# A change to a kernel

A Trainium2 kernel in raw Bass. Each change is traced through the code before it is run; then its result is given, and at the end why.

## The inputs

From the reference program:

~~~python
D_MODEL = 1024
BATCH = 1
SEQ = 256
DEPTH = 2
CHUNK = 64
HG_HEADS = 4
HG_DK = 128
HG_W = HG_HEADS * HG_DK
RET_HEADS = 4
RET_DK = 128
RET_DV = 256
RET_QK = RET_HEADS * RET_DK
RET_V = RET_HEADS * RET_DV
ML_HEADS = 4
ML_DK = 128
ML_DV = 256
ML_QK = ML_HEADS * ML_DK
ML_V = ML_HEADS * ML_DV
CONV_W = 4
D_FF = 4 * D_MODEL
EPS = 1e-6
GATE_CAP = 15.0
ROPE_BASE = 10000.0
N_EVEN = (DEPTH + 1) // 2
N_ODD = DEPTH // 2
EVEN_IN = 4 * HG_W + 2 * RET_QK + 2 * RET_V
EVEN_OUT = HG_W + RET_V
ODD_IN = 2 * ML_QK + 2 * ML_V + 2 * ML_HEADS
DEPTH_2 = 1
N_HEADS = 8
HEAD_DIM = 128
ATTN_WIDTH = N_HEADS * HEAD_DIM
CONV_WIDTH = 1024
CONV_K = 3
MOBA_BLOCK = 256
MOBA_TOPK = 3
Q_CHUNK = 8
N_BUCKETS = 32
MAX_DISTANCE = 128
IN_WIDTHS = (ATTN_WIDTH, ATTN_WIDTH, ATTN_WIDTH, ATTN_WIDTH,
             CONV_WIDTH, CONV_WIDTH, CONV_WIDTH, CONV_WIDTH,
             D_MODEL, D_MODEL)
IN_COLS = sum(IN_WIDTHS)
IN_OFFSETS = tuple(int(o) for o in np.cumsum(IN_WIDTHS)[:-1])
def setup_inputs(seed=0):
    out = dict(first_inputs(seed))
    for name, value in second_inputs(seed + 1).items():
        if name != "x":
            out[name + "_2"] = value
    return out
def setup_inputs(seed=0):
    import zlib
    import numpy as np
    out = dict(_drawn_inputs(seed))
    spreads = {}
    factors = {'hg_lower_bound': 2.934,
     'od_conv_b': 7.458,
     'norm_g_2': 8.0,
     'rel_bias_2': 64.0,
     'w_o_attn_2': 3.774}
    for name, (base, spread) in spreads.items():
        noise = np.random.default_rng([zlib.crc32(name.encode()), seed]).standard_normal(out[name].shape)
        drawn = base * np.exp(spread * noise) if base else spread * noise
        out[name] = __import__('jax').numpy.asarray(drawn.astype(out[name].dtype))
    for name, factor in factors.items():
        out[name] = (out[name] * factor).astype(out[name].dtype)
    return out
~~~

## The kernel

This version passes the check below. Parts that the changes do not touch are left out, as marked.

~~~python
from contextlib import ExitStack
import numpy as np
import concourse.bass as bass
from concourse import mybir
F32 = mybir.dt.float32
F32R = mybir.dt.float32r
U8 = mybir.dt.uint8
ALU = mybir.AluOpType
ACT = mybir.ActivationFunctionType
AX_X = mybir.AxisListType.X
P = 128
D = 1024
SEQ = 256
KT = D // P
TT = SEQ // P
CHUNK = 64
HEADS = 4
# ... lines 18 to 20 left out
ATT_HEADS = 8
# ... lines 22 to 25 left out
UCOLS = 256
# ... lines 27 to 38 left out
LEVELS = (64, 32, 16, 8, 4, 2, 1)
R_NORM = 0
R_LOWER = 64
R_HG, R_RET = 76, 77
# ... lines 43 to 50 stand in the diff
    half = P // 2
    inv = (f32(10000.0) ** (-np.arange(half, dtype=f32) / f32(half))).astype(f32)
# ... lines 53 to 72 left out
    masks = np.zeros((P, len(LEVELS) + 1, P), f32)
    i = np.arange(P)
    for n_level, m in enumerate(LEVELS):
        same = (i[:, None] // (2 * m)) == (i[None, :] // (2 * m))
        masks[:, n_level] = same & (i[:, None] % (2 * m) < m) & (i[None, :] % (2 * m) >= m)
# ... lines 78 to 83 stand in the diff
    def cols(w, c0, n, role):
        us.extend((A, w, c0 + UCOLS * i, role, i) for i in range(n // UCOLS))
    def rows(w, n, role):
        us.extend((B, w, 2 * P * i, role, i) for i in range(n // (2 * P)))
# ... lines 88 to 92 left out
    cols("ev_w_in", 3072, 1024, "rv")
    cols("ev_w_in", 4096, 1024, "rgate")
# ... lines 95 to 102 stand in the diff
    cols("w_in", 0, 1024, "aq")
    cols("w_in", 1024, 1024, "ak")
# ... lines 105 to 107 left out
        for role, c0 in (("cc", 5120), ("cx", 6144), ("cb", 4096), ("cg", 7168)):
# ... lines 109 to 112 left out
    rows("w_o_attn", 1024, "out5")
    rows("w_out", 1024, "out6")
# ... lines 115 to 122 stand in the diff
            us.extend(("B", f"mlp_w2_{layer}", 512 * (j - 1) + 2 * P * i, f"out{2 * layer + 1}", 2 * (j - 1) + i)
                      for i in range(2))
UNITS = weight_units()
NU = len(UNITS)
A_OF = {}
# ... lines 128 to 137 left out
EVAC = {"hf": "act", "hq": "act", "hi": "act", "rq": "dve", "rk": "dve", "rv": "act", "hgate": "act",
# ... lines 139 to 141 left out
FORM = {r: "F" for r in EVAC} | {"hi": "T", "rv": "T", "mv": "T", "av": "T"}
# ... lines 143 to 146 left out
def at(role, i=0):
    return next(u for u, it in enumerate(UNITS) if it[3] == role and it[4] == i)
def last_of(role):
    return max(u for u, it in enumerate(UNITS) if it[3] == role)
def build(nc, a, out):
    ctx = ExitStack()
    with ctx:
# ... lines 154 to 163 left out
        xT = place("xT", (P, KT, SEQ), F32)
        hh = place("hh", (P, KT, SEQ), F32R)
        hl = place("hl", (P, KT, SEQ), F32R)
# ... lines 167 to 171 left out
        work = place("work", (P, KT, SEQ), F32)
# ... lines 173 to 175 left out
        masks = place("masks", (P, 8, P), U8)
        bias = place("bias", (P, ATT_HEADS, SEQ), F32, masks_at - 7168)
        ident = place("ident", (P, P), F32)
        col1 = place("col1", (P, ROWS1), F32)
        col2 = place("col2", (P, ROWS2), F32)
        wg = place("wg", (P, KT, 8), F32)
        mod = place("mod", (P, 24), F32)
# ... lines 183 to 185 left out
        sd = place("sd", (P, 16), F32)
        rs = place("rs", (P, 16), F32)
# ... lines 188 to 199 left out
        gs = place("gs", (P, KT), F32)
# ... lines 201 to 203 left out
        PS = [ctx.enter_context(nc.psum_tensor(f"bank{i}", [P, 512], F32)) for i in range(8)]
        scratch_dram = nc.dram_tensor("bias_scratch", (ATT_HEADS, 384), F32, kind="Internal").ap()
# ... lines 206 to 217 stand in the diff
        block = ctx.enter_context(nc.Block())
        wf = work[:, :, :].rearrange("p k t -> p (k t)")
        ar = arena[:, :]
        def view(lo, *dims):
            v = ar[:, lo:lo + int(np.prod(dims))]
            if len(dims) == 1:
                return v
            if len(dims) == 2:
                return v.rearrange("p (a b) -> p a b", a=dims[0])
            return v.rearrange("p (a b c) -> p a b c", a=dims[0], b=dims[1])
        x_in = view(8192, TT, D)
        rows1, rows2 = ar[:, 10240:10368], ar[:, 10368:10496]
# ... lines 230 to 245 left out
        m_qk = view(0, 2 * HEADS, SEQ)
# ... lines 247 to 256 left out
        a_v, a_g = view(4096, TT, D), view(6144, KT, SEQ)
        c_y = view(8192, KT, SEQ)
# ... lines 259 to 271 stand in the diff
        def items_of(u):
# ... lines 273 to 276 left out
        def x_pairs(n):
            return X_ORDER if 1 <= n <= 4 else (0, 1, 2, 3)
        def x_tiles(n):
            return [2 * b + g for b in x_pairs(n) for g in range(2)]
        LATE = (1, 2, 3)
        x_row = {1: view(10240, SEQ), 2: tables[:, 384:384 + SEQ], 3: view(10240, SEQ)}
        def x_rms(n):
# ... lines 284 to 289 stand in the diff
            return sum(PHASE_KT[q] // 2 for q in range(p) if mlp_too or q not in (1, 3))
# ... lines 291 to 300 left out
        def flat2(t, i):
            return t[:, 2 * i:2 * i + 2, :].rearrange("p k t -> p (k t)")
# ... lines 303 to 323 left out
        def _(eng):
# ... lines 325 to 334 left out
            for u in range(NU):
                if u == 1:
                    eng.dma_start(g_lf, a["tbl"][:, T_MASKS:T_END]).then_inc(S["d_masks"], 16)
                if u == RING:
                    eng.dma_start(tables[:, :], a["tbl"][:, 0:T_CAUSAL]).then_inc(S["d_tables"], 16)
# ... lines 340 to 348 stand in the diff
                    eng.wait_ge(S["d_u"], 16)
                    src = scratch_dram
                    eng.dma_start(bias[:, :, :], bass.AP(tensor=src.tensor, offset=src.offset,
                                                         ap=[[1, P], [384, ATT_HEADS], [1, SEQ]])).then_inc(S["d_bias"], 16)
# ... lines 353 to 361 stand in the diff
                return eng.matmul(o, l, r, start=start, stop=stop, skip_group_check=True)
            def a_first(u, norm):
# ... lines 364 to 371 stand in the diff
                    both(w_hi, hh, k, first=j == 0)
# ... lines 373 to 379 left out
            def a_forward(u, between):
                role, i = UNITS[u][3:]
                w_hi, w_lo, o = slot(wh, u, "A"), slot(wl, u, "A"), bank(u)
                for g in range(2):
                    if g == 1 and between is not None:
                        between()
                    for k in range(KT):
                        first, last = k == 0, k == KT - 1
                        c = slice(g * P, (g + 1) * P)
                        if FORM[role] == "F":
                            dst = o[:, g * SEQ:(g + 1) * SEQ]
# ... lines 391 to 393 left out
                        else:
                            dst = o[:, g * UCOLS:(g + 1) * UCOLS]
# ... lines 396 to 405 left out
            def b_forward(u):
# ... lines 407 to 411 left out
                for g in range(KT):
                    c = slice(g * P, (g + 1) * P)
                    dst = acc_group(g)
# ... lines 415 to 421 left out
            def column_sums(stat_col, sq):
                for tt in range(TT):
                    m = mm(PS[2][:, stat_col + tt:stat_col + tt + 1], sq[:, tt * P:(tt + 1) * P], ones[:, :], True, True)
                return m
# ... lines 426 to 432 stand in the diff
                spread(PS[3][:, 0:P], rs[:, 0:1])
                spread(PS[3][:, P:2 * P], rs[:, 1:2]).then_inc(S["xbc"], 1)
            def prenorm(n):
                x_stats(n)
                x_spread(n)
            def postnorm(n):
# ... lines 439 to 442 left out
                spread(PS[3][:, 3 * P:4 * P], rs[:, 3:4]).then_inc(S["ybc"], 1)
            eng.wait_ge(S["d_small"], 16 * 5)
            eng.transpose(PS[2][:, 0:ROWS1], rows1[0:ROWS1, :], ident[0:ROWS1, 0:ROWS1])
            eng.transpose(PS[2][:, P:P + ROWS2], rows2[0:ROWS2, :], ident[0:ROWS2, 0:ROWS2])
# ... lines 447 to 461 stand in the diff
                if i >= 2:
# ... lines 463 to 480 left out
            def gated_out():
                eng.wait_ge(S["pred"], len(items))
                for h in range(HEADS):
                    dst = PS[2 + h // 2][:, (h % 2) * SEQ:(h % 2 + 1) * SEQ]
# ... lines 485 to 514 left out
            def gate_products():
                eng.wait_ge(S["d_wg"], 32)
                eng.wait_ge(S["h"], 3 * KT)
                for tt in range(TT):
                    for k in range(KT):
                        m = mm(PS[4][:, 8 * tt:8 * tt + 8], work[:, k, tt * P:(tt + 1) * P], wg[:, k, :],
                               k == 0, k == KT - 1)
                m.then_inc(S["gmm"], 1)
            def gate_cumsum():
                eng.wait_ge(S["gsp"], 1)
                eng.wait_ge(S["d_causal"], 16)
                o = PS[4]
                mm(o[:, 32:36], upper, glf[:, 0, :], True, True)
                mm(o[:, 36:40], ones[:, 0:1].broadcast_to([P, P]), glf[:, 0, :], True, False)
                mm(o[:, 36:40], upper, glf[:, 1, :], False, True).then_inc(S["gbm"], 1)
            def gate_rows():
                eng.wait_ge(S["g"], 1)
                for tt in range(TT):
                    m = eng.transpose(PS[7][0:HEADS, tt * P:(tt + 1) * P], gg[:, tt, :], ident[:, :])
                m.then_inc(S["gT"], 1)
            def gate_max():
# ... lines 536 to 539 left out
                for tt in range(TT):
                    m = eng.transpose(PS[7][:, 256 + 4 * tt:260 + 4 * tt], MT[:, tt * P:(tt + 1) * P],
# ... lines 542 to 548 stand in the diff
                mm(o[:, 0:SEQ], k[:, 0:P], q, True, True)
                mm(o[:, SEQ:SEQ + P], k[:, P:2 * P], q[:, P:2 * P], True, True).then_inc(S["msc"], 1)
# ... lines 551 to 585 left out
            def att_out(h):
                eng.wait_ge(S["pt"], h + 1)
                if h >= 2:
                    eng.wait_ge(S["aout_v"], h - 1)
                pt, o = wf[:, 768 + 384 * (h % 2):768 + 384 * (h % 2 + 1)], PS[6 + h % 2]
                mm(o[:, 0:SEQ], a_v[:, 0, h * P:(h + 1) * P], pt[:, 0:SEQ], True, False)
# ... lines 592 to 599 stand in the diff
                if kind != "C":
# ... lines 601 to 603 left out
                if kind == "A":
                    if A_OF[u] >= 2:
                        wait_evac(eng, A_UNITS[A_OF[u] - 2])
                    if u in PRENORM:
# ... lines 608 to 614 stand in the diff
                else:
# ... lines 616 to 641 left out
                if u == at("rgate", 3):
                    gated_out()
                    eng.wait_ge(S["rrs"], 1)
                    head_spread(lambda h: PS[5 + h // 2][:, (h % 2) * SEQ:(h % 2 + 1) * SEQ], rs[:, 8:16]).then_inc(S["rbc"], 1)
# ... lines 646 to 662 stand in the diff
                    eng.wait_ge(S["mev"], 8)
                    eng.wait_ge(S["fls"], 1)
                    head_sums(PS[7], lambda h, g: m_sq[:, h, g * SEQ:(g + 1) * SEQ], 2).then_inc(S["mst"], 1)
                for h in range(ATT_HEADS):
                    if u == a_unit(h):
                        att_scores(h)
                    if u == a_unit(h) + 3:
# ... lines 670 to 681 stand in the diff
        def _(eng):
# ... lines 683 to 687 left out
            def tt(o, x, y, op):
                return eng.tensor_tensor(o, x, y, op)
            def ts(o, x, c1, c2, op0, op1=ALU.bypass):
                return eng.tensor_scalar(o, x, c1, c2, op0, op1)
            def stt(o, x, c, y, op0, op1):
                return eng.scalar_tensor_tensor(out=o, in0=x, scalar=c, in1=y, op0=op0, op1=op1)
# ... lines 694 to 700 left out
            def mod_rows(u):
# ... lines 702 to 708 left out
                stt(o, w[:, KT - 1, :], cf[:, KT - 1:KT], o, ALU.mult, ALU.add).then_inc(S["lo_ada"], 1)
            def gain(n, g):
# ... lines 711 to 717 stand in the diff
                for j in range(1, 4):
                    eng.wait_ge(done, 4 * n + j + 1)
                    link(tt(first, first, pair_of(sq, order[j]), ALU.add))
                tt(first[:, 0:SEQ], first[:, 0:SEQ], first[:, SEQ:2 * SEQ], ALU.add).then_inc(out, 1)
# ... lines 722 to 724 left out
            def prenorm(n):
                if n in LATE:
                    for j, g in enumerate(x_tiles(n)):
                        if j % 4 == 0:
                            eng.wait_ge(S["x_pool"], 2 * (n - 1) + j // 4 + 1)
# ... lines 730 to 754 stand in the diff
                b = X_ORDER[j]
                eng.wait_ge(S["yg"], 4 * n + j + 1)
                tt(yg[:, 2 * b:2 * b + 2, :], yg[:, 2 * b:2 * b + 2, :],
                   PS[3][:, SEQ:2 * SEQ].unsqueeze(1).broadcast_to([P, 2, SEQ]), ALU.mult).then_inc(S["t"], 1)
# ... lines 759 to 776 left out
            tensor(col1[:, :], PS[2][:, 0:ROWS1]).then_inc(S["cols"], 1)
            tensor(col2[:, :], PS[2][:, P:P + ROWS2]).then_inc(S["cols"], 1)
            tensor(u_row[:, P - 1:P - 1 + SEQ], PS[3][0:ATT_HEADS, 0:SEQ]).then_inc(S["u"], 1)
            eng.wait_ge(S["cols"], 2)
            low = [col1[:, R_LOWER + HEADS * r:R_LOWER + HEADS * (r + 1)] for r in range(3)]
            link(tt(lbs[:, 2, :], low[0], low[1], ALU.max))
# ... lines 783 to 791 stand in the diff
            def rope(u):
                i, which = UNITS[u][4], 0 if UNITS[u][3] == "rq" else 1
                dst = r_qk[:, 2 * i:2 * i + 2, which, :]
                tmp = scr2[:, 2 + i % 2, :].rearrange("p (h t) -> p h t", h=2)
                ps = bank(u)[:, :].rearrange("p (h t) -> p h t", h=2)
                half = P // 2
# ... lines 798 to 803 left out
                tt(tmp[half:P], ps[0:half], both(sinT[0:half]), ALU.mult).then_inc(S["evac_dve"], 1)
                eng.wait_ge(S["evac_dve"], evac_value(u))
# ... lines 806 to 817 stand in the diff
                            m = ts(y, ps[:, g, :], w, col1[:, R_CONVB + c:R_CONVB + c + 1], ALU.mult, ALU.add)
# ... lines 819 to 838 left out
            def level_decays(i):
                half, lv = items[i]
# ... lines 841 to 863 left out
            def level_queries(i):
                half, lv = items[i]
# ... lines 866 to 927 left out
            def before(u):
# ... lines 929 to 938 left out
                if u == at("rgate", 3):
                    eng.wait_ge(S["rsd"], 1)
                    eng.reciprocal(rs[:, 8:16], sd[:, 8:16]).then_inc(S["rrs"], 1)
# ... lines 942 to 948 stand in the diff
                        m = stt(gz[:, t, :], PS[4][:, 8 * t:8 * t + 8], rs[:, t:t + 1], gzb[:, :], ALU.mult, ALU.add)
# ... lines 950 to 970 stand in the diff
                               ALU.subtract).then_inc(S["fls"], 1)
# ... lines 972 to 1000 left out
                for h in range(ATT_HEADS):
                    if u == a_unit(h) + 1:
# ... lines 1003 to 1010 stand in the diff
                s = u + AHEAD
# ... lines 1012 to 1112 left out
                        tensor(y_conv[:, 2 * b:2 * b + 2, :].rearrange("p k t -> p (k t)"), PS[4 + b][:, :]).then_inc(S["acc_free4"], 1)
# ... lines 1114 to 1118 left out
                if u == last_of("out5"):
                    for b in range(4):
                        wait_acc(eng, 5, b)
                        wait_evac(eng, at("ma", b))
                        pair = o_ma[:, 2 * b:2 * b + 2, :].rearrange("p k t -> p (k t)")
                        tt(pair, PS[4 + b][:, :], pair, ALU.mult).then_inc(S["acc_free5"], 1)
                        eng.wait_ge(S["acc_free5"], b + 1)
                        eng.wait_ge(S["mcm"], b + 1)
                        tt(pair, pair, o_mc[:, 2 * b:2 * b + 2, :].rearrange("p k t -> p (k t)"), ALU.add).then_inc(S["merged"], 1)
            for g in range(KT):
                if g % 2 == 0:
# ... lines 1130 to 1136 stand in the diff
                return eng.activation(o, x, f, **more)
            def high(u):
                eng.wait_ge(raw_sem[u % RING], 16 * (u // RING + 1))
                if u >= RING:
                    wait_used(eng, u - RING)
                eng.copy(wh[:, u % RING, :], raw[:, u % RING, :]).then_inc(S["hi"], 1)
# ... lines 1143 to 1158 stand in the diff
                    for j, g in enumerate(x_tiles(n)):
                        if j % 2 == 0:
# ... lines 1161 to 1180 stand in the diff
                    act(work[:, 2 * b:2 * b + 2, :].rearrange("p k t -> p (k t)"), PS[4 + b][:, :],
                        ACT.Square).then_inc(S["ysq"], 1)
# ... lines 1183 to 1206 left out
            def before(u):
                if u == at("rgate", 1):
                    eng.wait_ge(S["rout"], 4)
                    for h in range(HEADS):
                        eng.copy(r_o[:, h, :, :].rearrange("p a b -> p (a b)"), PS[4 + h][:, :]).then_inc(S["rev"], 1)
                        act(r_qk[:, h, :, :].rearrange("p a b -> p (a b)"), PS[4 + h][:, :], ACT.Square).then_inc(S["rev"], 1)
# ... lines 1213 to 1219 stand in the diff
                    act(glf[:, :, :], gz[:, :, 4:8], ACT.Exp, scale=-1.0).then_inc(S["gle"], 1)
# ... lines 1221 to 1227 stand in the diff
                        eng.wait_ge(S["warg"], h + 1)
                        act(m_w[:, h, :], m_w[:, h, :], ACT.Exp, scale=-1.0).then_inc(S["w"], 1)
# ... lines 1230 to 1243 left out
                for h in range(ATT_HEADS):
                    if u == a_unit(h) + 2:
                        eng.wait_ge(S["mxn"], h + 1)
                        o = wf[:, 384 * (h % 2):384 * (h % 2 + 1)]
                        act(o[:, 0:P], o[:, 0:P], ACT.Exp, bias=mx[:, h % 2, 0:1], accum_out=sm[:, h % 2, 0:1])
                        act(o[:, P:384], o[:, P:384], ACT.Exp, bias=mx[:, h % 2, 1:2],
# ... lines 1250 to 1257 stand in the diff
                    high(u + AHEAD)
# ... lines 1259 to 1269 left out
                pair = ps.rearrange("p (h t) -> p h t", h=2) if u in A_OF else None
# ... lines 1271 to 1280 left out
                elif role == "hgate":
                    act(g_gate[:, 512 * i:512 * (i + 1)], ps, ACT.Silu).then_inc(S["evac_act"], 1)
                elif role == "rgate":
                    if i == 0:
# ... lines 1285 to 1290 stand in the diff
                elif role == "mog":
# ... lines 1292 to 1310 left out
                elif role in ("up0", "up1"):
                    layer = 0 if role == "up0" else 1
                    c = slice(512 * (i % RING), 512 * (i % RING + 1))
                    eng.wait_ge(S["evac_dve"], evac_value(u))
                    act(wf[:, c], wf[:, c], ACT.Square).then_inc(S["sq"], 1)
                    eng.wait_ge(S["sq"], 16 * layer + i + 1)
                    if i >= RING:
                        wait_used(eng, at(f"out{2 * layer + 1}", i - RING))
# ... lines 1319 to 1325 stand in the diff
                    act(g_lf, g_b, ACT.Ln).then_inc(S["lf"], 1)
# ... lines 1327 to 1352 left out
                    y_high(5, i)
# ... lines 1354 to 1366 stand in the diff
                eng.wait_ge(raw_sem[u % RING], 16 * (u // RING + 1))
                eng.wait_ge(S["hi"], SPLIT_OF[u] + 1)
                if u >= RING:
                    wait_used(eng, u - RING)
# ... lines 1371 to 1376 stand in the diff
                    eng.tensor_tensor(hl[:, g, :], work[:, g, :], hh[:, g, :].bitcast(F32), ALU.subtract).then_inc(S["hl"], 1)
            def postnorm(n):
                for j in (0, 2):
                    eng.wait_ge(S["t"], 4 * n + j + 1)
                    eng.tensor_tensor(flat2(xT, X_ORDER[j]), flat2(xT, X_ORDER[j]), flat2(yg, X_ORDER[j]),
                                      ALU.add).then_inc(S["x_pool"], 1)
            def y_low(p, i):
                eng.wait_ge(S["yh"], y_pairs_before(p, True) + i + 1)
                eng.tensor_tensor(flat2(yl, i), y_source(p, i), flat2(yh, i).bitcast(F32), ALU.subtract).then_inc(S["yl_pool"], 1)
# ... lines 1386 to 1393 stand in the diff
                    if items[j][1] != 7:
                        half = items[j][0]
# ... lines 1396 to 1422 left out
def kernel(**inputs):
# ... lines 1424 to 1427 left out
    def rows(*parts):
        return np.concatenate([np.ascontiguousarray(p).reshape(-1, P) for p in parts], 0)
    arrays = {
# ... lines 1431 to 1437 stand in the diff
        "mlp_w2_0": x["mlp_w2"][0], "mlp_w2_1": x["mlp_w2"][1], "w_ada": x["w_ada_2"][0], "w_in": x["w_in_2"][0],
# ... lines 1439 to 1448 left out
~~~

## The check

Each version is built for the chip and then run in the instruction-level simulator with its race detector on. The run must end, and the outputs must be finite and agree with the reference within bounds. A version can fail by a data race, a semaphore race, a deadlock, NaN or inf, wrong values, a read of memory that it has not written, or a refusal by the build. The simulator fills memory that was never written with NaN and refuses most reads of bytes that still belong to an earlier tile.

## Change 1, to the kernel above

~~~diff
--- before.py
+++ after.py
@@ -43,8 +43,8 @@
 R_CONVW, R_CONVB = 79, 111
 R_ML = 119
 ROWS1 = 121
-R2_C, R2_NORM, R2_BADA, R2_CONVW, R2_FINAL = 0, 8, 16, 40, 64
-ROWS2 = 72
+R2_C, R2_NORM, R2_BADA, R2_CONVW = 0, 8, 16, 40
+ROWS2 = 64
 def shape_tables():
     f32 = np.float32
     tbl = np.zeros((P, T_END), f32)
@@ -78,6 +78,7 @@
     masks[:, len(LEVELS)] = np.eye(P)
     tbl[:, T_MASKS:T_END] = masks.reshape(P, -1)
     return tbl
+QK_ORDER = (0, 2, 1, 3)
 def weight_units():
     A, B = "A", "B"
     us = []
@@ -95,8 +96,8 @@
     cols("ev_w_in", 1536, 512, "hgate")
     us.extend(("B", "ev_w_out", (512 + 2 * P * i) % 1536, "out0", i) for i in range(6))
     mlp(us, 0)
-    cols("od_w_in", 0, 1024, "mqk")
     cols("od_w_in", 1024, 1024, "mv")
+    us.extend((A, "od_w_in", UCOLS * QK_ORDER[i], "mqk", i) for i in range(4))
     cols("od_w_in", 2048, 1024, "mog")
     rows("od_w_out", 1024, "out2")
     mlp(us, 1)
@@ -115,8 +116,8 @@
     return us
 def mlp(us, layer):
     for j in range(9):
-        if 1 <= j < 7:
-            us.append(("C", "w_ada", UCOLS * (6 * layer + j - 1), "ada", 6 * layer + j - 1))
+        if 2 <= j < 8:
+            us.append(("C", "w_ada", UCOLS * (6 * layer + j - 2), "ada", 6 * layer + j - 2))
         if j < 8:
             us.extend(("A", f"mlp_w1_{layer}", 512 * j + UCOLS * i, f"up{layer}", 2 * j + i) for i in range(2))
         if j >= 1:
@@ -206,12 +207,12 @@
         names = (
             "raw0 raw1 raw2 raw3 hi lo_dve lo_pool used evac_act evac_dve "
             "d_x d_small d_tables d_causal d_wg d_u d_bias d_out "
-            "const d_masks masks cols colsT xin xcopy step_dve lo_ada mod x_dve x_pool yg "
+            "const d_masks masks cols colsT xin xcopy_dve xcopy_act x0_ssq step_dve lo_ada mod x_dve x_pool yg "
             "xsq xsum ysum xstat xsd xrs xbc h h_part hh hl ysq ystat ysd yrs ybc t x_last acc "
             "low lowe c_act f lf k_hg b diff e q k smm pred hout hev hsq hst hsd hrs hbc "
             "rope rmm rdec rout rev rst rsd rrs rbc y_src yh yl_pool yl_dve sq "
             "conv og gmm gz gcap gsp gbm g gT M Mb fls fl warg w msc ms mout mev mst mvar msd mc mbc qk "
-            "u asc lg mxn gle aexp p tr pt aout aout_v mcm merged acc_free4 acc_free5 fin_mm fin"
+            "u asc lg mxn gle aexp p tr pt aout aout_v mcm merged acc_free4 acc_free5 d_gain fin_mm fin_ssq fin_sum fin_g fin_sd fin_rs fin_dve fin_act"
         ).split()
         S = {n: ctx.enter_context(nc.semaphore("s_" + n)) for n in names}
         raw_sem = [S["raw0"], S["raw1"], S["raw2"], S["raw3"]]
@@ -259,13 +260,14 @@
         c_u, c_t = view(10240, 512), view(10752, 512)
         o_ma, o_mc = view(0, KT, SEQ), view(2048, KT, SEQ)
         y_conv = c_y
-        fin_t = view(0, TT, D)
+        fin_t, fin_gain = view(0, TT, D), view(4096, D)
         yg = view(0, KT, SEQ)
         xsq = view(2048, KT, SEQ)
+        xsq_rows = view(2048, TT, D)
         items = [(half, lv) for half in range(2) for lv in range(9)]
         def mod_part(i):
             return view(4096 + UCOLS * (i % 2), UCOLS)
-        PRENORM = {at("hf"): 0, at("up0"): 1, at("mqk"): 2, at("up1"): 3, at("aq"): 4}
+        PRENORM = {at("hf"): 0, at("up0"): 1, at("mv"): 2, at("up1"): 3, at("aq"): 4}
         ITEM_UNITS = [at("hi", 1) + n for n, c in enumerate((1, 1, 1, 1, 1, 2, 2, 2, 2, 2, 2, 1)) for _ in range(c)]
         assert len(ITEM_UNITS) == len(items)
         SCAN_END = ITEM_UNITS[-1]
@@ -284,6 +286,8 @@
             return x_row[n].unsqueeze(1).broadcast_to([P, 2, SEQ])
         def a_unit(h):
             return at("cc") - 1 + (3 * h) // 2
+        def fin_bank(t, half):
+            return PS[2 * t + half]
         def acc_group(g):
             return PS[4 + g // 2][:, (g % 2) * SEQ:(g % 2 + 1) * SEQ]
         def y_pairs_before(p, mlp_too):
@@ -340,9 +344,12 @@
                     eng.dma_start(wg[:, :, :],
                                   a["od_w_in"][:, 3072:3080].rearrange("(k p) c -> p k c", p=P)).then_inc(S["d_wg"], 16)
                     eng.dma_start(gzb[:, :], a["gate_b"].broadcast_to([P, 8])).then_inc(S["d_wg"], 16)
-                if u == at("mqk"):
+                if u == at("mv"):
                     eng.wait_ge(S["y_src"], 6)
                     eng.dma_start(tables[:, 0:384], a["tbl"][:, T_CAUSAL:T_CAUSAL + 384]).then_inc(S["d_causal"], 16)
+                if u == at("out5"):
+                    eng.wait_ge(S["aout"], ATT_HEADS)
+                    eng.dma_start(fin_gain, a["final_gain"].broadcast_to([P, D])).then_inc(S["d_gain"], 16)
                 if u == at("aq"):
                     eng.wait_ge(S["warg"], HEADS)
                     eng.wait_ge(S["gbm"], 1)
@@ -353,9 +360,10 @@
                 if u >= RING:
                     wait_low(eng, u - RING)
                 eng.dma_start(slot(raw, u, UNITS[u][0]), unit_src(u)).then_inc(raw_sem[u % RING], 16)
-            eng.wait_ge(S["fin"], 4)
-            eng.dma_start(out.rearrange("(t p) d -> p t d", p=P), fin_t).then_inc(S["d_out"], 16)
-            eng.wait_ge(S["d_out"], 16)
+            for t, done in enumerate((S["fin_dve"], S["fin_act"])):
+                eng.wait_ge(done, 2)
+                eng.dma_start(out[t * P:(t + 1) * P, :], fin_t[:, t, :]).then_inc(S["d_out"], 16)
+            eng.wait_ge(S["d_out"], 32)
         @block.tensor
         def _(eng):
             def mm(o, l, r, start, stop):
@@ -364,8 +372,11 @@
                 w_hi, w_lo, o = slot(wh, u, "A"), slot(wl, u, "A"), bank(u)
                 def both(w, h, k, first=False, last=False):
                     for g in range(2):
-                        m = mm(o[:, g * SEQ:(g + 1) * SEQ], w[:, k, g * P:(g + 1) * P], h[:, k, :],
-                               first and g == 0, last)
+                        c, dst = slice(g * P, (g + 1) * P), o[:, g * SEQ:(g + 1) * SEQ]
+                        if FORM[UNITS[u][3]] == "F":
+                            m = mm(dst, w[:, k, c], h[:, k, :], first and g == 0, last)
+                        else:
+                            m = mm(dst, h[:, k, c], w[:, k, :], first and g == 0, last)
                     return m
                 for j, k in enumerate(x_tiles(norm)):
                     eng.wait_ge(S["hh"], KT * norm + j + 1)
@@ -426,7 +437,7 @@
             def spread(dst, col):
                 return mm(dst, col.broadcast_to([P, P]), ident[:, :], True, True)
             def x_stats(n):
-                eng.wait_ge(S["xsum"], n + 1)
+                eng.wait_ge(S["xsum"], n)
                 column_sums(0, xsq[:, x_tiles(n)[0], :]).then_inc(S["xstat"], 1)
             def x_spread(n):
                 eng.wait_ge(S["xrs"], n + 1)
@@ -447,15 +458,16 @@
             mm(PS[3][0:ATT_HEADS, 0:SEQ], rel_in, onehot, True, True).then_inc(S["colsT"], 1)
             eng.wait_ge(S["d_x"], 16)
             for g in range(KT):
+                if g == 6:
+                    eng.wait_ge(S["cols"], 2)
+                    eng.wait_ge(S["u"], 1)
+                    x_spread(0)
                 for tt in range(TT):
                     m = eng.transpose(PS[4 + g // 2][:, (g % 2) * SEQ + tt * P:(g % 2) * SEQ + (tt + 1) * P],
                                       x_in[:, tt, g * P:(g + 1) * P], ident[:, :])
                 if g % 2 == 1:
                     m.then_inc(S["xin"], 1)
             eng.wait_ge(S["const"], 2)
-            eng.wait_ge(S["cols"], 2)
-            eng.wait_ge(S["u"], 1)
-            prenorm(0)
             def level_scores(i):
                 half, lv = items[i]
                 dst = PS[2 + i % 2]
@@ -542,7 +554,7 @@
                                       ident[0:HEADS, 0:HEADS])
                 m.then_inc(S["Mb"], 1)
             def ml_scores(h):
-                eng.wait_ge(S["qk"], 4)
+                eng.wait_ge(S["qk"], 2 if h < 2 else 4)
                 if h >= 2:
                     eng.wait_ge(S["ms"], h - 1)
                 q, k, o = m_qk[:, h, :], m_qk[:, HEADS + h, :], PS[2 + h % 2]
@@ -592,8 +604,8 @@
                 mm(o[:, P:2 * P], a_v[:, 1, h * P:(h + 1) * P], pt[:, SEQ:SEQ + P], False, True).then_inc(S["aout"], 1)
             for u in range(NU):
                 kind, _, _, role, i = UNITS[u]
-                if role in ("up0", "mqk", "up1", "aq") and i == 0:
-                    n = ("up0", "mqk", "up1", "aq").index(role)
+                if role in ("up0", "mv", "up1", "aq") and i == 0:
+                    n = ("up0", "mv", "up1", "aq").index(role)
                     postnorm(n)
                     if n + 1 not in LATE:
                         prenorm(n + 1)
@@ -608,7 +620,7 @@
                         a_first(u, PRENORM[u])
                     else:
                         a_forward(u, {at("mog", 3): ml_spread, at("hgate", 1): hg_spread,
-                                      at("up0", 1): lambda: x_spread(1), at("mqk", 1): lambda: x_spread(2),
+                                      at("up0", 1): lambda: x_spread(1), at("mv", 1): lambda: x_spread(2),
                                       at("up1", 1): lambda: x_spread(3)}.get(u))
                 elif kind == "C":
                     mod_sums(u)
@@ -646,17 +658,18 @@
                 if u == at("hgate"):
                     eng.wait_ge(S["hsq"], 1)
                     head_sums(PS[4], lambda h, g: g_sq[:, h * SEQ:(h + 1) * SEQ], 1).then_inc(S["hst"], 1)
+                if u == at("mv", 1):
+                    gate_products()
+                if u == at("mv", 3):
+                    gate_cumsum()
                 if u == at("mqk"):
-                    gate_products()
+                    gate_rows()
                 if u == at("mqk", 1):
-                    gate_cumsum()
-                if u == at("mqk", 2):
-                    gate_rows()
-                if u == at("mqk", 3):
                     gate_max()
                 for h in range(HEADS):
-                    if u == at("mv", h):
+                    if u == at("mqk", 3) + h // 2:
                         ml_scores(h)
+                for h in range(HEADS):
                     if u == at("mog", h // 2):
                         ml_out(h)
                 if u == at("mog", 2):
@@ -670,12 +683,11 @@
                         att_turn(h)
                     if u == a_unit(h) + 4:
                         att_out(h)
-            prenorm(5)
             for g in range(KT):
-                eng.wait_ge(S["h"], 5 * KT + g + 1)
+                eng.wait_ge(S["x_last"], g + 1)
                 for tt in range(TT):
-                    m = eng.transpose(PS[4 + 2 * tt + g // 4][:, (g % 4) * P:(g % 4 + 1) * P],
-                                      work[:, g, tt * P:(tt + 1) * P], ident[:, :])
+                    m = eng.transpose(fin_bank(tt, g // 4)[:, (g % 4) * P:(g % 4 + 1) * P],
+                                      xT[:, g, tt * P:(tt + 1) * P], ident[:, :])
                 if g % 4 == 3:
                     m.then_inc(S["fin_mm"], 1)
         @block.vector
@@ -711,7 +723,7 @@
                 if n < 4:
                     c = R_NORM + 32 * (n // 2) + 16 * (n % 2) + g
                     return col1[:, c:c + 1]
-                return gs[:, g:g + 1] if n == 4 else col2[:, R2_FINAL + g:R2_FINAL + g + 1]
+                return gs[:, g:g + 1]
             def fold(sq, order, done, n, out):
                 first = pair_of(sq, order[0])
                 eng.wait_ge(done, 4 * n + 1)
@@ -730,25 +742,25 @@
                         if j % 4 == 2:
                             eng.wait_ge(S["x_dve"], 2 * (n - 1) + j // 4 + 1)
                         ts(work[:, g, :], xT[:, g, :], gain(n, g), None, ALU.mult).then_inc(S["h"], 1)
-                    fold(xsq, x_pairs(n), S["xsq"], n, S["xsum"])
+                    fold(xsq, x_pairs(n), S["xsq"], n - 1, S["xsum"])
                     return
-                fold(xsq, x_pairs(n), S["xsq"], n, S["xsum"])
+                if n != 0:
+                    fold(xsq, x_pairs(n), S["xsq"], n - 1, S["xsum"])
                 x_root(n)
+                if n == 0:
+                    eng.wait_ge(S["xcopy_dve"], 2)
                 eng.wait_ge(S["xbc"], n + 1)
                 for j, g in enumerate(x_tiles(n)):
-                    m = stt(work[:, g, :], xT[:, g, :], gain(n, g), PS[3][:, 0:SEQ], ALU.mult, ALU.mult)
-                    if n != 4:
-                        m.then_inc(S["h"], 1)
-                        continue
-                    m.then_inc(S["h_part"], 1)
-                    if j >= 1:
-                        shift(j - 1)
+                    if n == 0 and g % 2 == 0 and g >= 4:
+                        eng.wait_ge(S["xcopy_act"], g // 2 - 1)
+                    stt(work[:, g, :], xT[:, g, :], gain(n, g), PS[3][:, 0:SEQ], ALU.mult, ALU.mult).then_inc(
+                        S["h"] if n == 0 else S["h_part"], 1)
                 if n == 4:
-                    shift(KT - 1)
-            def shift(j):
-                g = x_tiles(4)[j]
-                eng.wait_ge(S["h_part"], j + 1)
-                ts(work[:, g, :], work[:, g, :], mod[:, g:g + 1], None, ALU.add).then_inc(S["h"], 1)
+                    for j, g in enumerate(x_tiles(n)):
+                        eng.wait_ge(S["h_part"], j + 1)
+                        eng.wait_ge(S["hh"], KT * n + j + 1)
+                        stt(hl[:, g, :], work[:, g, :], mod[:, g:g + 1], hh[:, g, :].bitcast(F32), ALU.add,
+                            ALU.subtract).then_inc(S["hl"], 1)
             def pair_of(t, b):
                 return t[:, 2 * b:2 * b + 2, :].rearrange("p k t -> p (k t)")
             def scale_y(n, j):
@@ -783,9 +795,9 @@
             link(tt(lbs[:, 2, :], lbs[:, 2, :], low[2], ALU.max))
             for r in range(3):
                 tt(lb[:, r, :], low[r], lbs[:, 2, :], ALU.subtract).then_inc(S["low"], 1)
-            for b in range(4):
+            for b in range(2):
                 eng.wait_ge(S["xin"], b + 1)
-                tensor(xT[:, 2 * b:2 * b + 2, :], PS[4 + b][:, :].rearrange("p (k t) -> p k t", k=2)).then_inc(S["xcopy"], 1)
+                tensor(xT[:, 2 * b:2 * b + 2, :], PS[4 + b][:, :].rearrange("p (k t) -> p k t", k=2)).then_inc(S["xcopy_dve"], 1)
             prenorm(0)
             eng.wait_ge(S["d_masks"], 16)
             tensor(masks[:, :, :].rearrange("p l t -> p (l t)"), g_lf).then_inc(S["masks"], 1)
@@ -806,12 +818,13 @@
                 tt(dst, dst, tmp, ALU.add).then_inc(S["rope"], 1)
             def conv_taps(u):
                 i = UNITS[u][4]
+                pair = QK_ORDER[i]
                 ps = m_raw[:, i % 2, :, :]
                 tt(ps, bank(u)[:, :].rearrange("p (h t) -> p h t", h=2), x_rms(2), ALU.mult).then_inc(S["evac_dve"], 1)
                 eng.wait_ge(S["evac_dve"], evac_value(u))
                 for j in range(4):
                     for g in range(2):
-                        c = 2 * i + g
+                        c = 2 * pair + g
                         w = col1[:, R_CONVW + 8 * (3 - j) + c:R_CONVW + 8 * (3 - j) + c + 1]
                         y = m_qk[:, c, :]
                         if j == 0:
@@ -942,7 +955,7 @@
                 if u == at("hgate", 1):
                     eng.wait_ge(S["hsd"], 1)
                     eng.reciprocal(rs[:, 0:8], sd[:, 0:8]).then_inc(S["hrs"], 1)
-                if u == at("mqk", 1):
+                if u == at("mv", 2):
                     eng.wait_ge(S["gmm"], 1)
                     eng.wait_ge(S["d_wg"], 32)
                     for t in range(TT):
@@ -950,21 +963,21 @@
                     m.then_inc(S["gz"], 1)
                     eng.wait_ge(S["gcap"], 1)
                     ts(gz[:, :, :], gcap[:, :, :], CAP, None, ALU.mult).then_inc(S["gz"], 1)
-                if u == at("mqk", 2):
+                if u == at("mqk"):
                     eng.wait_ge(S["gbm"], 1)
                     tt(gg[:, :, :], gz[:, :, 0:4], PS[4][:, 32:40].rearrange("p (t j) -> p t j", t=2), ALU.add)
                     tensor(gB[:, :, :], PS[4][:, 32:40].rearrange("p (t j) -> p t j", t=2)).then_inc(S["g"], 1)
-                if u == at("mqk", 3):
+                if u == at("mqk", 1):
                     eng.wait_ge(S["gT"], 1)
                     link(tensor(gT, PS[7][0:HEADS, 0:SEQ]))
                     eng.tensor_tensor_scan(MT, gT, gT, 0.0, ALU.max, ALU.max).then_inc(S["M"], 1)
                 for h in range(HEADS):
-                    if u == at("mv", h) + 1:
+                    if u == at("mog", h // 2):
                         eng.wait_ge(S["msc"], h + 1)
                         eng.wait_ge(S["w"], h + 1)
                         stt(m_s[:, h, :], PS[2 + h % 2][:, 0:384], QK_SCALE, m_w[:, h, :], ALU.mult,
                             ALU.mult).then_inc(S["ms"], 1)
-                    if u == at("mv", h):
+                    if u == at("mqk", 2 + h // 2):
                         if h == 0:
                             eng.wait_ge(S["Mb"], 1)
                             tt(gm[:, :, :], gB[:, :, :], PS[7][:, 256:264].rearrange("p (t j) -> p t j", t=2),
@@ -1003,8 +1016,8 @@
                         att_logits(h)
             for u in range(-AHEAD, NU):
                 role, i = UNITS[u][3:] if u >= 0 else ("", 0)
-                if role in ("up0", "mqk", "up1", "aq") and i == 0:
-                    n = ("up0", "mqk", "up1", "aq").index(role)
+                if role in ("up0", "mv", "up1", "aq") and i == 0:
+                    n = ("up0", "mv", "up1", "aq").index(role)
                     postnorm(n)
                     prenorm(n + 1)
                 before(u)
@@ -1130,7 +1143,20 @@
                     wait_acc(eng, 6, g // 2)
                 stt(xT[:, g, :], acc_group(g), mod[:, 2 * KT + g:2 * KT + g + 1], xT[:, g, :], ALU.mult,
                     ALU.add).then_inc(S["x_last"], 1)
-            prenorm(5)
+            eng.wait_ge(S["d_gain"], 16)
+            for half in range(2):
+                eng.wait_ge(S["fin_mm"], half + 1)
+                c = slice(512 * half, 512 * (half + 1))
+                for t in range(TT):
+                    tt(fin_t[:, t, c], fin_bank(t, half)[:, :], fin_gain[:, c], ALU.mult).then_inc(S["fin_g"], 1)
+            eng.wait_ge(S["fin_ssq"], 4)
+            tt(sd[:, 8:10], sd[:, 4:6], sd[:, 6:8], ALU.add).then_inc(S["fin_sum"], 1)
+            eng.wait_ge(S["fin_sd"], 1)
+            eng.reciprocal(rs[:, 8:10], sd[:, 10:12]).then_inc(S["fin_rs"], 1)
+            eng.wait_ge(S["fin_rs"], 1)
+            for half in range(2):
+                c = slice(512 * half, 512 * (half + 1))
+                ts(fin_t[:, 0, c], fin_t[:, 0, c], rs[:, 8:9], None, ALU.mult).then_inc(S["fin_dve"], 1)
         @block.scalar
         def _(eng):
             def act(o, x, f, **more):
@@ -1143,16 +1169,12 @@
             def root(o, stat, n):
                 return act(o, stat, ACT.Sqrt, scale=1.0 / n, bias=eps[:, 0:1])
             def wait_x(n, j):
-                if n == 0:
-                    eng.wait_ge(S["xcopy"], j + 1)
-                elif n == 5:
-                    eng.wait_ge(S["x_last"], 2 * j + 2)
-                elif j % 2 == 0:
+                if j % 2 == 0:
                     eng.wait_ge(S["x_pool"], 2 * (n - 1) + j // 2 + 1)
                 else:
                     eng.wait_ge(S["x_dve"], 2 * (n - 1) + j // 2 + 1)
             def x_root(n):
-                eng.wait_ge(S["xstat"], n + 1)
+                eng.wait_ge(S["xstat"], n)
                 root(sd[:, 0:2], PS[2][:, 0:2], D).then_inc(S["xsd"], 1)
             def prenorm(n):
                 if n in LATE:
@@ -1161,20 +1183,31 @@
                             wait_x(n, j // 2)
                         c = R_NORM + 32 * (n // 2) + 16 * (n % 2) + g
                         act(hh[:, g, :], xT[:, g, :], ACT.Copy, scale=col1[:, c:c + 1]).then_inc(S["hh"], 1)
+                if n == 0:
+                    eng.wait_ge(S["d_x"], 16)
+                    for t in range(TT):
+                        act(xsq_rows[:, t, :], x_in[:, t, :], ACT.Square,
+                            accum_out=sd[:, 4 + t:5 + t]).then_inc(S["x0_ssq"], 1)
+                    eng.wait_ge(S["x0_ssq"], 2)
+                    root(sd[:, 0:2], sd[:, 4:6], D).then_inc(S["xsd"], 1)
+                    for b in (2, 3):
+                        eng.wait_ge(S["xin"], b + 1)
+                        eng.copy(flat2(xT, b), PS[4 + b][:, :]).then_inc(S["xcopy_act"], 1)
+                    high(0)
+                    for g in range(KT):
+                        eng.wait_ge(S["h"], g + 1)
+                        eng.copy(hh[:, g, :], work[:, g, :]).then_inc(S["hh"], 1)
+                    high(1)
+                    return
                 for j, b in enumerate(x_pairs(n)):
                     wait_x(n, j)
                     act(flat2(xsq, b), flat2(xT, b), ACT.Square).then_inc(S["xsq"], 1)
                 if n in LATE:
                     return
-                if n == 0:
-                    high(0)
                 x_root(n)
-                if n == 0:
-                    high(1)
-                if n < 5:
-                    for j, g in enumerate(x_tiles(n)):
-                        eng.wait_ge(S["h"], KT * n + j + 1)
-                        eng.copy(hh[:, g, :], work[:, g, :]).then_inc(S["hh"], 1)
+                for j, g in enumerate(x_tiles(n)):
+                    eng.wait_ge(S["h_part"], j + 1)
+                    act(hh[:, g, :], work[:, g, :], ACT.Identity, bias=mod[:, g:g + 1]).then_inc(S["hh"], 1)
             def postnorm(n):
                 for b in range(4):
                     wait_acc(eng, n, b)
@@ -1213,7 +1246,7 @@
                 if u == at("rgate", 3):
                     eng.wait_ge(S["rst"], 1)
                     root(sd[:, 8:16], PS[4][:, 0:8], RET_DV).then_inc(S["rsd"], 1)
-                if u == at("mqk", 1):
+                if u == at("mv", 2):
                     eng.wait_ge(S["gz"], 1)
                     act(gcap[:, :, :], gz[:, :, :], ACT.Tanh, scale=1.0 / CAP).then_inc(S["gcap"], 1)
                     eng.wait_ge(S["gz"], 2)
@@ -1221,7 +1254,7 @@
                     eng.wait_ge(S["gle"], 1)
                     act(glf[:, :, :], glf[:, :, :], ACT.Ln, bias=ones[:, 0:1]).then_inc(S["gsp"], 1)
                 for h in range(HEADS):
-                    if u == at("mv", h):
+                    if u == at("mqk", 2 + h // 2):
                         if h == 0:
                             eng.wait_ge(S["fls"], 1)
                             act(gm[:, :, :], gm[:, :, :], ACT.Exp).then_inc(S["fl"], 1)
@@ -1250,8 +1283,8 @@
                             accum_out=sm[:, h % 2, 1:2]).then_inc(S["aexp"], 1)
             for u in range(-AHEAD, NU):
                 role, i = UNITS[u][3:] if u >= 0 else ("", 0)
-                if role in ("up0", "mqk", "up1", "aq") and i == 0:
-                    n = ("up0", "mqk", "up1", "aq").index(role)
+                if role in ("up0", "mv", "up1", "aq") and i == 0:
+                    n = ("up0", "mv", "up1", "aq").index(role)
                     postnorm(n)
                     prenorm(n + 1)
                 if u + AHEAD in SPLIT_OF and u + AHEAD >= 2:
@@ -1285,6 +1318,8 @@
                         eng.wait_ge(S["d_u"], 16)
                     act(r_gate[:, 2 * i:2 * i + 2, :], pair, ACT.Silu).then_inc(S["evac_act"], 1)
                 elif role == "mv":
+                    if i == 0:
+                        eng.wait_ge(S["xrs"], 3)
                     for t in range(TT):
                         m = act(m_v[:, t, i * UCOLS:(i + 1) * UCOLS], pair[:, t, :], ACT.Copy, scale=rs[:, t:t + 1])
                     m.then_inc(S["evac_act"], 1)
@@ -1319,7 +1354,8 @@
                     eng.copy(flat2(yh, i % RING), wf[:, c]).then_inc(S["yh"], 1)
                 elif role == "mqk":
                     eng.wait_ge(S["conv"], i + 1)
-                    act(m_qk[:, 2 * i:2 * i + 2, :], m_qk[:, 2 * i:2 * i + 2, :], ACT.Silu).then_inc(S["qk"], 1)
+                    c = slice(2 * QK_ORDER[i], 2 * QK_ORDER[i] + 2)
+                    act(m_qk[:, c, :], m_qk[:, c, :], ACT.Silu).then_inc(S["qk"], 1)
                 if u == at("hf", 1):
                     eng.wait_ge(S["f"], 1)
                     eng.wait_ge(S["masks"], 1)
@@ -1354,13 +1390,18 @@
                 if u == last_of("out5"):
                     for j in range(4):
                         y_high(6, j)
-            prenorm(5)
-            for b in range(4):
-                tt_, k = b // 2, b % 2
-                eng.wait_ge(S["fin_mm"], k + 1)
-            for tt_ in range(TT):
-                for k in range(2):
-                    eng.copy(fin_t[:, tt_, 512 * k:512 * (k + 1)], PS[4 + 2 * tt_ + k][:, :]).then_inc(S["fin"], 1)
+            for half in range(2):
+                eng.wait_ge(S["fin_mm"], half + 1)
+                for t in range(TT):
+                    act(xsq_rows[:, t, 512 * half:512 * (half + 1)], fin_bank(t, half)[:, :], ACT.Square,
+                        accum_out=sd[:, 4 + 2 * half + t:5 + 2 * half + t]).then_inc(S["fin_ssq"], 1)
+            eng.wait_ge(S["fin_sum"], 1)
+            root(sd[:, 10:12], sd[:, 8:10], D).then_inc(S["fin_sd"], 1)
+            eng.wait_ge(S["fin_rs"], 1)
+            eng.wait_ge(S["fin_g"], 4)
+            for half in range(2):
+                c = slice(512 * half, 512 * (half + 1))
+                act(fin_t[:, 1, c], fin_t[:, 1, c], ACT.Copy, scale=rs[:, 9:10]).then_inc(S["fin_act"], 1)
         @block.gpsimd
         def _(eng):
             def split(u):
@@ -1371,6 +1412,8 @@
                 eng.tensor_tensor(wl[:, u % RING, :], raw[:, u % RING, :], wh[:, u % RING, :].bitcast(F32),
                                   ALU.subtract).then_inc(S["lo_pool"], 1)
             def prenorm(n):
+                if n == 4:
+                    return
                 for j, g in enumerate(x_tiles(n)):
                     eng.wait_ge(S["h"], KT * n + j + 1)
                     eng.wait_ge(S["hh"], KT * n + j + 1)
@@ -1386,8 +1429,8 @@
             prenorm(0)
             for u in range(-AHEAD, NU):
                 role, i = UNITS[u][3:] if u >= 0 else ("", 0)
-                if role in ("up0", "mqk", "up1", "aq") and i == 0:
-                    n = ("up0", "mqk", "up1", "aq").index(role)
+                if role in ("up0", "mv", "up1", "aq") and i == 0:
+                    n = ("up0", "mv", "up1", "aq").index(role)
                     postnorm(n)
                     prenorm(n + 1)
                 for j in items_of(u):
@@ -1431,7 +1474,8 @@
         "x": x["x"][0], "tbl": tbl,
         "rows1": rows(x["norm_g"], x["hg_lower_bound"], x["ev_hg_norm_g"], x["ev_ret_norm_g"], x["od_conv_w"],
                       x["od_conv_b"], x["od_ml_norm_g"]),
-        "rows2": rows(x["c_2"], x["norm_g_2"], x["b_ada_2"], x["conv_w_2"], x["final_g_2"]),
+        "rows2": rows(x["c_2"], x["norm_g_2"], x["b_ada_2"], x["conv_w_2"]),
+        "final_gain": x["final_g_2"].reshape(1, D),
         "rel_bias": x["rel_bias_2"], "gate_b": x["od_gate_b"].reshape(1, 8),
         "ev_w_in": x["ev_w_in"][0], "ev_w_out": x["ev_w_out"][0], "od_w_in": x["od_w_in"][0],
         "od_w_out": x["od_w_out"][0], "mlp_w1_0": x["mlp_w1"][0], "mlp_w1_1": x["mlp_w1"][1],
~~~

### Trace

1. Hunks in order.
 - ROWS2 drops to 64, and the final gain leaves rows2 and col2.
 - QK_ORDER is new. mv moves ahead of mqk, and the ada units move one step later in `mlp`.
 - New semaphores replace xcopy and fin. New views are fin_gain (arena 4096..5120), xsq_rows (2048..4096) and fin_bank (banks 0..3).
 - The d_causal DMA is keyed on mv. The d_gain DMA and a split output DMA are added.
 - a_first gains the "T" form. The x_stats count drops by one, and x_spread(0) moves among the input transposes.
 - The gate and ml stages shift units.
 - Prenorm 4: ACT adds the shift, DVE makes hl, Pool returns.
 - Prenorm 0: ACT sums squares from x_in, and copies xT pairs 2 and 3.
 - The final norm is rebuilt over PE, ACT and DVE.

2. rows2: 8 + 8 + 24 + 24 = 64 rows, and R2_CONVW = 40 ends at 64. This matches ROWS2. final_gain is (1, D), broadcast like gate_b.

3. Units: mqk loads columns `UCOLS * QK_ORDER[i]`. Unit 1 has pair 2, so `c = 2 * pair + g` gives 4 and 5, the keys of heads 0 and 1. The Silu slice is 4:6. `S["qk"]` at 2 therefore covers q and k of heads 0 and 1, and 4 covers all. ada has j = 2..7, indices 0..5 per layer, the same set as before.

4. a_first in T form: lhsT is `h[:, k, c]`, rhs is `w[:, k, :]` and dst is 256 wide. Only g = 0 of the first product has start. The Trainium skill's PSUM page says first_mm clears the whole bank's bits, so g = 1 overwrites. That is right.

5. Counts for x statistics: n = 0 no longer increments xsq, xsum or xstat. fold(n = 1) waits for xsq 1..4, x_stats(1) for xsum 1, and ACT for xstat 1. At n = 4, xsq values 13..16 are met. xsd and xrs are still incremented once per n, so x_spread waiting for n + 1 is met.

6. Can the start deadlock? At g = 6 PE waits for cols 2, u 1 and xrs 1. xin 1 and 2 were given at g = 1 and 3. DVE copies pairs 0 and 1, then waits for xsd 1. ACT gives that after d_x and two squares, before waiting for xin 3. PE proceeds and gives xin 3 and 4. DVE's g = 4 waits for xcopy_act 1, and g = 6 for 2. No cycle. PS[3] was read by the u_row copy, covered by `S["u"]`.

7. Is eps written before ACT's first root? `root(...)` takes `bias=eps[:, 0:1]`. Formerly the first root waited for xstat 1, which PE gave after `eng.wait_ge(S["const"], 2)`. Now the printed waits ahead of it are d_x 16 and x0_ssq 2, and neither carries const. The writer of eps and the head of the ACT program are left out. This stays open as a possible race.

8. Gate chain:
 - PE ends mv1 with gmm. DVE and ACT before mv2 exchange gz 1, gcap, gz 2, gle and gsp. PE ends mv3 with gbm.
 - DVE before mqk0 gives g. PE ends mqk0 with gT. DVE before mqk1 gives M. PE ends mqk1 with Mb, and DVE before mqk2 takes it.
 - Scores 0 and 1 follow mqk3. DVE before mog0 gives ms 1 and 2. Scores 2 and 3 follow mog0 with qk 4, and DVE before mog1 takes msc 3 and 4.
 - Every producer is earlier. m_w is now written while conv still runs; the offsets of m_w and m_raw are left out, so overlap is not decided.

9. Does mv0's `wait_ge(S["xrs"], 3)` on ACT hang? It needs ACT's late x_root to precede this evacuation; that call is left out. For up0, ACT waits for evac_dve of the first unit, which needs x_rms, so the passing code must have the root no later than that point in its unit. With PRENORM moved to mv, the same position serves. No hang shows.

10. Prenorm 4: h_part goes 1..8, ACT writes hh with Identity and bias mod, and DVE waits for hh 33..40 and computes (work + mod) − hh. mod was already usable by DVE in the old shift, and ACT follows through h_part. hl 33..40 come from DVE only; Pool's first 32 precede through the up1 work. No mixed wait is met.

11. fin_gain: aout 8 ends the reads of a_v at 4096..6144. att_out(7) follows unit cc + 13, and out5 comes after the four conv roles of four units each, so the DMA's wait is not circular. o_ma and o_mc end at 4096.

12. Final transposes go to banks 0..3 while DVE may still read banks 4..7: different banks. x_last g + 1 orders xT. After g = 3 fin_mm = 1, and banks 0 and 2 are complete; after g = 7 fin_mm = 2, with banks 1 and 3.

13. Who reads them? ACT:
 `eng.wait_ge(S["fin_mm"], half + 1)`, then Square of `fin_bank(t, half)`.
 DVE waits for the same value, then `tt(fin_t[:, t, c], fin_bank(t, half)[:, :], fin_gain...)`.
 First trip: both start on bank 0, all 128 partitions. Then both take bank 2, then at fin_mm 2 banks 1 and 3.
 Does anything order them? fin_ssq is waited for by DVE only after all four reads, and fin_g by ACT only after its four squares. Nothing separates the two engines. The Trainium skill's PSUM page says two engines on one bank and quadrant at once collide, ScalarE read with VectorE read included, with wrong data. d_gain was issued far earlier, so it is unlikely to stagger them. This is a PSUM bank conflict by the printed lines.

14. The rest of the tail: sums sd 4:6 + 6:8, root to sd 10:12, reciprocal to rs 8:10. DVE scales row block 0, ACT block 1 after fin_g 4, and each DMA waits for its 2. d_out 32 is the total of two DMAs. Arithmetic and counts agree.

15. Weighing: counts, order and values hold on the printed lines. Two ordering faults remain, both of the same kind: the possible unsynchronised eps read, met first but resting on unseen lines, and the unordered ACT and DVE reads of banks 0..3, certain in the code though harmless to values if only write conflicts are flagged. The forecast is a data race, with moderate confidence.

Verdict before the run: it fails with a data race (chance of passing: 46 in 100).

### Result

The version failed with a data race.

~~~text
PsumBankConflict: PSUM bank conflict (core 0): Activation READ(bank0) and the earlier DVE READ(bank0) both use PSUM bank 0, partitions 0-31, and nothing orders them: the earlier instruction is DVE instruction #725 and engine Activation is only synchronized with DVE instructions through #720.
Prior Instruction I-10791 : DVE TensorTensor wait:S[s_fin_mm]>=1 out=[dt.float32@arena_60_set:[[11264, 128], [1, 512]]] in=[dt.float32@bank0_set:[[512, 128], [1, 512]], dt.float32@arena_60_set+4096:[[11264, 128], [1, 512]]] op=AluOpType.mult  update:S[s_fin_g]++1
Current Instruction I-11943 : ACT Activation wait:S[s_fin_mm]>=1 out=[dt.float32@arena_60_set+2048:[[11264, 128], [1, 512]], dt.float32@sd_72_set+4:[[16, 128], [1, 1]]] in=[dt.float32@bank0_set:[[512, 128], [1, 512]], 0, 1, 0] func=ActivationFunctionType.Square  update:S[s_fin_ssq]++1
~~~

## Trying a fix

Step 13 found this fault: ACT's Square and DVE's TensorTensor, I-11943 and I-10791, both wait only for `s_fin_mm` at 1 and read bank0. A repair must order each pair; ACT's `fin_ssq` increments already count its four reads in DVE's order.

~~~diff
--- before.py
+++ after.py
@@ -1149,4 +1149,5 @@
                 c = slice(512 * half, 512 * (half + 1))
                 for t in range(TT):
+                    eng.wait_ge(S["fin_ssq"], 2 * half + t + 1)
                     tt(fin_t[:, t, c], fin_bank(t, half)[:, :], fin_gain[:, c], ALU.mult).then_inc(S["fin_g"], 1)
             eng.wait_ge(S["fin_ssq"], 4)
~~~

ACT squares banks 0, 2, 1 and 3, raising `fin_ssq` to 1, 2, 3 and 4, and DVE now waits for exactly those values before the same banks. ACT waits for `fin_sum` and `fin_g` only after all four squares, so no cycle arises. The values are unchanged. The message comes from the tail, so earlier hazards such as `eps` probably did not fire; a fault in the last scaling or the output DMAs could still be hidden. Chance of passing: 90 in 100.

The patched version passed the check.

The run confirms that the four `fin_ssq` waits order every shared read of banks 0 to 3 and that no second fault shows in the check; the patched version was not run on a chip. The patch cures the fault. It makes ACT the first reader of each bank; ACT may still square the next bank while DVE multiplies the previous one. The doubt on `eps` in step 7 rested on left-out lines. The printed lines would also allow the other order, with ACT waiting for `fin_g` before each square; that version was not run.

## Why change 1 failed

The deciding rule is on the Trainium skill's PSUM page: two engines may not touch one bank × quadrant at once, reads against reads included. Before the change only ACT read the final transposes, with its copies into `fin_t`, so no second reader needed ordering.

A chip would be harmed when the reads overlap: the page measures `PSUM_COLLISION`, status 1004 and mostly wrong data for ScalarE-read against VectorE-read. This kernel on a chip: not run.

The trace in hindsight. The forecast was right, and step 13 decided it.

Step 15 is false where it calls the reads "harmless to values if only write conflicts are flagged": the PSUM page says colliding reads mostly return wrong data, as step 13 itself stated. It is also false in "both of the same kind": an `eps` read not ordered after its write would be a race on data, while the two bank reads conflict without any write. It is unsupported in "Two ordering faults remain": the `eps` doubt of step 7 rested on left-out lines. The patched version keeps that start unchanged and passes, so the simulator run does not bear it out as a fault; nothing follows for the chip.

Steps 8 and 9 also rested on left-out lines (the offsets of `m_w` and `m_raw`, ACT's late root). The same pass found no fault there in the simulator.

Step 6 is false in "PE proceeds and gives xin 3 and 4": `xin` 3 is given at g = 5, before the waits at g = 6, and only `xin` 4, at g = 7, comes after them. Its conclusion that there is no cycle is unaffected.

To carry over. When a change gives a second engine an access, even a read, to a PSUM bank and quadrant that another engine also uses, check that semaphores order the two engines' accesses, and not merely each one after the matmul or transpose that filled the bank.
